# A change to a kernel

A Trainium2 kernel in Tile. Each change is traced through the code before it is run; then its result is given, and at the end why.

## The inputs

From the reference program:

~~~python
D_MODEL = 2048
BATCH = 1
SEQ = 256
DEPTH = 1
N_META = 16
HEAD_DIM = 64
RWKV_HEADS = 16
RWKV_WIDTH = RWKV_HEADS * HEAD_DIM
FOX_HEADS = 16
FOX_WIDTH = FOX_HEADS * HEAD_DIM
DECAY_LORA = 96
AAA_LORA = 96
GATE_LORA = 256
D_FF = -(-8 * D_MODEL // (3 * 256)) * 256
Q_BLOCK = 128
RMS_EPS = 1e-6
GN_EPS = 64e-5
ATTN_SCALE = HEAD_DIM ** -0.5
RWKV_SPLITS = (RWKV_WIDTH, 2 * RWKV_WIDTH, 3 * RWKV_WIDTH,
               3 * RWKV_WIDTH + DECAY_LORA, 3 * RWKV_WIDTH + DECAY_LORA + AAA_LORA)
RWKV_COLS = 3 * RWKV_WIDTH + DECAY_LORA + AAA_LORA + GATE_LORA
FOX_SPLITS = (FOX_WIDTH, 2 * FOX_WIDTH, 3 * FOX_WIDTH)
FOX_COLS = 3 * FOX_WIDTH + FOX_HEADS
N_IN = RWKV_COLS + FOX_COLS + 2 * D_MODEL
kernel_name = 'hybrid_rwkv7_fox_meta_gated_block'
F32 = jnp.float32
_drawn_inputs = setup_inputs
def setup_inputs(seed: int = 0) -> dict:
    key = jax.random.key(seed)
    ks = jax.random.split(key, 24)
    nrm = lambda k, shape, scale: jax.random.normal(k, shape, F32) * scale
    Dp = DEPTH
    return {
        'x': nrm(ks[0], (BATCH, SEQ, D_MODEL), 1.0),
        'meta_tokens': nrm(ks[1], (N_META, D_MODEL), 1.0),
        'norm1_g': 1.0 + nrm(ks[2], (Dp, D_MODEL), 0.05),
        'w_in': nrm(ks[3], (Dp, D_MODEL, N_IN), D_MODEL ** -0.5),
        'rwkv_mu': jax.random.uniform(ks[4], (Dp, RWKV_COLS), F32, 0.0, 1.0),
        'rwkv_w0': jax.random.uniform(ks[5], (Dp, RWKV_WIDTH), F32, -5.0, -1.0),
        'rwkv_w2': nrm(ks[6], (Dp, DECAY_LORA, RWKV_WIDTH), 0.5 * DECAY_LORA ** -0.5),
        'rwkv_a0': nrm(ks[7], (Dp, RWKV_WIDTH), 0.1),
        'rwkv_a2': nrm(ks[8], (Dp, AAA_LORA, RWKV_WIDTH), 0.5 * AAA_LORA ** -0.5),
        'rwkv_g2': nrm(ks[9], (Dp, GATE_LORA, RWKV_WIDTH), GATE_LORA ** -0.5),
        'rwkv_k_k': 0.85 + nrm(ks[10], (Dp, RWKV_WIDTH), 0.05),
        'rwkv_k_a': 1.0 + nrm(ks[11], (Dp, RWKV_WIDTH), 0.05),
        'rwkv_r_k': nrm(ks[12], (Dp, RWKV_HEADS, HEAD_DIM), 0.1),
        'rwkv_gn_w': 1.0 + nrm(ks[13], (Dp, RWKV_WIDTH), 0.05),
        'rwkv_gn_b': nrm(ks[14], (Dp, RWKV_WIDTH), 0.01),
        'fox_q_norm_g': 1.0 + nrm(ks[15], (Dp, HEAD_DIM), 0.05),
        'fox_k_norm_g': 1.0 + nrm(ks[16], (Dp, HEAD_DIM), 0.05),
        'fox_f_bias': jax.random.uniform(ks[17], (Dp, FOX_HEADS), F32, 1.0, 4.0),
        'w_branch_a': nrm(ks[18], (Dp, RWKV_WIDTH, D_MODEL), RWKV_WIDTH ** -0.5),
        'w_branch_b': nrm(ks[19], (Dp, FOX_WIDTH, D_MODEL), FOX_WIDTH ** -0.5),
        'w_o': nrm(ks[20], (Dp, D_MODEL, D_MODEL), D_MODEL ** -0.5),
        'norm2_g': 1.0 + nrm(ks[21], (Dp, D_MODEL), 0.05),
        'w_gate_up': nrm(ks[22], (Dp, D_MODEL, 2 * D_FF), D_MODEL ** -0.5),
        'w_down': nrm(ks[23], (Dp, D_FF, D_MODEL), D_FF ** -0.5),
    }
def setup_inputs(seed=0):
    import zlib
    import numpy as np
    out = dict(_drawn_inputs(seed))
    spreads = {}
    factors = {'rwkv_w2': 6.449,
     'rwkv_a0': 4.238,
     'rwkv_k_k': 21.54,
     'rwkv_k_a': 3.464,
     'rwkv_gn_w': 3.502,
     'rwkv_gn_b': 28.693,
     'fox_q_norm_g': 7.979,
     'fox_k_norm_g': 5.95}
    for name, (base, spread) in spreads.items():
        noise = np.random.default_rng([zlib.crc32(name.encode()), seed]).standard_normal(out[name].shape)
        drawn = base * np.exp(spread * noise) if base else spread * noise
        out[name] = __import__('jax').numpy.asarray(drawn.astype(out[name].dtype))
    for name, factor in factors.items():
        out[name] = (out[name] * factor).astype(out[name].dtype)
    return out
~~~

## The kernel

This version passes the check below. Parts that the changes do not touch are left out, as marked.

~~~python
import math
from contextlib import ExitStack
import concourse.bass as bass
import concourse.tile as tile
from concourse import mybir
from concourse._compat import with_exitstack
from concourse.masks import make_identity
F32 = mybir.dt.float32
F32R = mybir.dt.float32r
I32 = mybir.dt.int32
AF = mybir.ActivationFunctionType
ALU = mybir.AluOpType
AX = mybir.AxisListType
PSUM = bass.MemoryType.PSUM
DRAM = bass.MemoryType.DRAM
P = 128
D = 2048
NMETA = 16
T = 256
L = NMETA + T
HD = 64
MR = HD + NMETA
W = 1024
DFF = 5632
RMS_EPS = 1e-6
GN_EPS = 64e-5
KAPPA = math.exp(-0.5)
NEG = -1.0e30
R1, R2 = 0.703952253, 2.38924456
ROOT = 0.375 * R1
KT = D // P
C_FOX = 3520
C_FL = 6592
C_GATE = 6608
COLS = {}
NCOL = 0
for _n, _k in (("n1", 16), ("mu", 24), ("mu_w", 1), ("mu_a", 1), ("mu_g", 2), ("w0", 8), ("a0", 8), ("k_k", 8),
               ("k_a", 8), ("r_k", 8), ("gn_w", 8), ("gn_b", 8), ("q_g", 1), ("k_g", 1), ("n2", 16)):
    COLS[_n] = NCOL
    NCOL += _k
NLO = 464
RAWB = 4
WB = 4
ZB = 6
MB = 4
EB = 8
GATEB = 3
PSM = 4
WCOLS = 4 * L
PLACE = (0, 16, 24)
APART = (1, 32, 32)
PLACE_T = (8, 16)
SHIFT = 96
LANES = 108
BETWEEN = 2
MIX = 0.47
FAST = list(range(4, 14))
SLOW = [i for i in range(22) if i not in FAST]
ORDER = [SLOW[:4] + [i for pair in zip(FAST, SLOW[4:] + FAST[-1:]) for i in pair],
         SLOW[:1] + [i for pair in zip(FAST, SLOW[1:]) for i in pair] + SLOW[11:]]
# ... lines 61 to 67 stand in the diff
HOP = 3050
SPREAD = 12000
PREP = 5200
LANE = 24000
GAP = 250
HOLD = 3500
LERP = 2800
BIAS = 30000
STEP = 1000
NORM = 6500
SUMS = 3500
X_V = 1900
X_SC = 1600
X_EXP = 1100
X_DIV = 2600
X_PT = 2000
X_PT0 = 4400
Y_SQ = 1400
N_SUM = 2000
N_FIRST = 1800
N_ROOT = 3600
Y_KK = 2900
Y_DECAY = 1400
Y_AB = 6000
Y_MAT = 2900
Y_NEXT = 5200
Y_BONUS = 1200
Y_TRBK = 1400
Y_TRV = 1100
Y_TR0 = 1600
Y_RHS = 1400
Y_U = 1400
Y_XT = 1400
Y_QT = 1200
Y_GN = 1400
FORGET = 14000
SCALES = 2500
@with_exitstack
def hybrid_block(ctx, tc, A, out, dbg=None):
    nc = tc.nc
    dbg = dbg or {}
    x = A["x"][0]
    w_in = A["w_in"][0]
    def dump(name, ap):
        if name in dbg:
            nc.sync.dma_start(dbg[name], ap)
    cp = ctx.enter_context(tc.tile_pool(name="cp", bufs=1))
    wp = ctx.enter_context(tc.tile_pool(name="wp", bufs=1))
    psm = ctx.enter_context(tc.tile_pool(name="psm", bufs=PSM, space=PSUM))
    psa = ctx.enter_context(tc.tile_pool(name="psa", bufs=8 - PSM, space=PSUM))
    dp = ctx.enter_context(tc.tile_pool(name="dp", bufs=1, space=DRAM))
    def main_ps(name):
        return psm.tile([P, 512], F32, tag="main", name=name)
    def aux_ps(name):
        return psa.tile([P, 512], F32, tag="aux", name=name)
    ident = cp.tile([P, P], F32, tag="ident", name="ident")
    make_identity(nc, ident)
    bones = cp.tile([P, P], F32R, tag="bones", name="bones")
    bsum = cp.tile([P, 2], F32, tag="bsum", name="bsum")
    nc.gpsimd.memset(bsum, 0.0)
    mup = cp.tile([P, P], F32, tag="mup", name="mup")
    cmask = cp.tile([P, P], F32, tag="cmask", name="cmask")
    nc.gpsimd.memset(cmask, 0.0)
    nc.gpsimd.affine_select(out=cmask, in_=cmask, compare_op=ALU.is_ge, fill=NEG, base=0,
                            pattern=[[-1, P]], channel_multiplier=1)
    for h in range(2):
        rows = slice(h * HD, (h + 1) * HD)
        nc.gpsimd.memset(bsum[rows, h:h + 1], 1.0)
        nc.gpsimd.memset(mup[rows, :], 1.0)
        for i, op in enumerate((ALU.is_gt, ALU.is_ge)):
            v = mup[rows, i * HD:(i + 1) * HD]
# ... lines 139 to 197 left out
    raw0 = wp.tile([P, 1024], F32, tag="raw", name="raw", bufs=RAWB)
# ... lines 199 to 209 left out
    def xsplit(i, m):
        k = 2 * i + m
        src, sc = (xs[i][:, m, :], vc("n1", k)) if k > 0 else (x0[:, :L], x0[:, L:])
        nc.scalar.activation(xh[:, k, :], src, AF.Copy, scale=sc)
        nc.vector.scalar_tensor_tensor(xl[:, k, :], src, sc, xh[:, k, :].bitcast(F32),
                                       op0=ALU.mult, op1=ALU.subtract)
    def squares(i):
        if i == 0:
            for m, src in enumerate((x0[:, :L], xs[0][:, 1, :])):
                nc.scalar.activation(xsum[:, m, :], src, AF.Square)
            return
        nc.scalar.activation(xs[i], xs[i], AF.Square)
        nc.vector.tensor_tensor(xsum, xsum, xs[i], op=ALU.add)
    def rsqrt_steps(pool, y, x, shape, tag):
        t = shape if pool is None else pool.tile(shape, F32, tag=tag, name=tag)
        nc.vector.tensor_scalar(y.bitcast(I32), x.bitcast(I32), -0.5, 1595932665.0, op0=ALU.mult, op1=ALU.add)
        nc.vector.tensor_tensor(t, y, y, op=ALU.mult)
        nc.vector.scalar_tensor_tensor(t, x, -1.0, t, op0=ALU.mult, op1=ALU.mult)
        nc.vector.scalar_tensor_tensor(y, t, R2, y, op0=ALU.add, op1=ALU.mult)
# ... lines 229 to 231 left out
        nc.vector.scalar_tensor_tensor(t, t, 10.0 / 3.0, t, op0=ALU.add, op1=ALU.mult)
        nc.vector.tensor_scalar(t, t, ROOT, 5.0 * ROOT, op0=ALU.mult, op1=ALU.add)
# ... lines 234 to 238 left out
    def rstd1():
        parts = [et(f"{n}1").bitcast(F32R) for n in ("xqh", "xql")]
        split(*parts, xsum)
        def back():
# ... lines 243 to 246 left out
            nc.vector.tensor_scalar(ms, ps, 1.0 / D, RMS_EPS, op0=ALU.mult, op1=ALU.add)
# ... lines 248 to 258 left out
    def wload(parts, n, between=None, lay=None):
        raw = wp.tile([P, 1024], F32, tag="raw", name="raw", bufs=RAWB)
        wh = wp.tile([P, WCOLS], F32R, tag="wh", name="wh", bufs=WB)
        wl = wp.tile([P, WCOLS], F32R, tag="wl", name="wl", bufs=WB)
        if lay is not None:
            (_, _, shape, ((_, src),)), = parts
            odd, *first = lay
            nc.sync.dma_start(raw.rearrange("p (k c) -> p k c", c=shape[1]), src)
            if odd is None:
                rr = raw.rearrange("p (r c) -> p r c", c=T)
                th, tl = (t.rearrange("p (r c) -> p r c", c=L)[:, :, s:s + T] for t, s in zip((wh, wl), first))
            else:
                rr = raw.rearrange("p (j q c) -> p q j c", q=2, c=shape[1])
                th, tl = ((t if odd else t[:, s:s + 1024]).rearrange("p (q e) -> p q e", q=2)
                          [:, :, odd and s:(odd and s) + 512].rearrange("p q (j c) -> p q j c", c=shape[1])
                          for t, s in zip((wh, wl), first))
            nc.scalar.activation(th, rr, AF.Copy)
            nc.vector.tensor_tensor(tl, rr, th.bitcast(F32), op=ALU.subtract)
            return [(th, tl)]
        res = []
        for prow, c0, shape, srcs in parts:
# ... lines 280 to 283 left out
            kw = {f"d{i}": d for i, d in enumerate(shape)}
            def v(t):
                return t[:prow, c0:c0 + size].rearrange(f"p ({names}) -> p {names}", **kw)
            for sel, src in srcs:
                nc.sync.dma_start(v(raw)[sel], src)
# ... lines 289 to 291 left out
            nc.scalar.activation(wh[:prow, cs_], raw[:prow, cs_], AF.Copy)
            nc.vector.tensor_tensor(wl[:prow, cs_], raw[:prow, cs_], wh[:prow, cs_].bitcast(F32), op=ALU.subtract)
# ... lines 294 to 296 left out
    def kblock(ap):
        return ap.rearrange("(k p) c -> p k c", p=P)
    def mm3(ps, wh, wl, ah, al, first, last):
        nc.tensor.matmul(ps, wh, ah, start=first, stop=False)
        nc.tensor.matmul(ps, wh, al, start=False, stop=False)
# ... lines 302 to 346 left out
    def run(jobs):
        for load, mul in jobs:
# ... lines 349 to 361 left out
    def halves(dst, ps):
        nc.scalar.activation(dst, ps[:, :T], AF.Copy)
        nc.vector.tensor_tensor(dst, dst, ps[:, T:], op=ALU.add)
    def cm_jobs(wap, nk, act, n0, n, post, alloc=main_ps, name="cm", two=True, lay=PLACE):
# ... lines 366 to 368 left out
        def mk(q):
            def load():
                return wload([(P, 0, [kb, cols], [((ALL,), kblock(wap[q * kb * P:(q + 1) * kb * P, :]))])], 1024,
# ... lines 372 to 391 left out
    def lerp(ps, rows, mucol, dst, full, later=None):
# ... lines 393 to 401 left out
        if later is None:
            nc.vector.tensor_tensor(d[:rows, :n], pr, cu, op=ALU.subtract)
        else:
            nc.gpsimd.tensor_tensor(d[:rows, :n], pr, cu, op=ALU.subtract)
        def finish():
            nc.vector.scalar_tensor_tensor(dst, d[:rows, :n], mucol, cu, op0=ALU.mult, op1=ALU.add)
# ... lines 408 to 415 left out
    def split(hi, lo_, src):
        nc.scalar.activation(hi, src, AF.Copy)
        nc.vector.tensor_tensor(lo_, src, hi.bitcast(F32), op=ALU.subtract)
# ... lines 419 to 430 left out
    def lora_jobs():
        box = []
        def mk(q):
            def load():
                raw = raw0 if q == 0 else wp.tile([P, 1024], F32, tag="raw", name="raw", bufs=RAWB)
                wh = wp.tile([P, WCOLS], F32R, tag="wh", name="wh", bufs=WB)
                wl = wp.tile([P, WCOLS], F32R, tag="wl", name="wl", bufs=WB)
                if q > 0:
                    nc.sync.dma_start(raw[:, :2 * NLO], A["lora"][q])
                if 0 < q < 7:
                    xload(q + 1)
                for k in range(2):
                    cs = slice(k * NLO, (k + 1) * NLO)
                    if q == 0 and k == 0:
                        nc.vector.tensor_copy(wh[:, cs], raw[:, cs])
                    xsplit(q, k)
                    if q > 0 or k > 0:
                        nc.scalar.activation(wh[:, cs], raw[:, cs], AF.Copy)
                    nc.vector.tensor_tensor(wl[:, cs], raw[:, cs], wh[:, cs].bitcast(F32), op=ALU.subtract)
# ... lines 450 to 453 left out
            def mul(w):
# ... lines 455 to 459 left out
                for k in range(2):
                    kt = q * 2 + k
                    if q == 0:
                        for i, (w_, x_) in enumerate(((wh, xh), (wh, xl), (wl, xh))):
                            for ps, c0, m, n0, n in outs:
                                nc.tensor.matmul(ps[:m, :n], w_[:, k, c0:c0 + m], x_[:, kt, n0:n0 + n],
# ... lines 466 to 472 left out
                if q == 7:
                    for i, rows in enumerate((96, 112)):
# ... lines 475 to 486 left out
    def lora_post(pw, pa, pg0, pg1):
# ... lines 488 to 490 left out
        split(twh, twl, tw[:96, :L])
        ad = zt_("ad")
        lerp(pa, 96, vc("mu_a")[:96], ad[:96, :L], True)
        split(adh, adl, ad[:96, :L])
        nc.vector.tensor_tensor(fl[flr, :], pa[flr, :L], rsb[flr], op=ALU.mult)
        nc.vector.tensor_scalar(fl[flr, :], fl[flr, :], vc("mu_a")[flr], None, op0=ALU.add)
        for i, pg in enumerate((pg0, pg1)):
# ... lines 498 to 500 left out
            split(sgh[:, i, :], sgl[:, i, :], sg[:, :T])
    def forget_gate():
# ... lines 503 to 507 left out
        nc.vector.scalar_tensor_tensor(fa[flr, :L], fl[flr, :], 0.0, fa[flr, :L], op0=ALU.min, op1=ALU.subtract)
        nc.vector.tensor_tensor_scan(fc[flr, :], ones[flr, 0:1].to_broadcast([16, L]),
                                     fa[flr, :L], 0.0, op0=ALU.mult, op1=ALU.add)
# ... lines 511 to 531 left out
    def head_sums(dst, sqs, name):
# ... lines 533 to 537 left out
        return [(dst[:, 4 * i:4 * i + 4], ps[:, 4 * i:4 * i + 4]) for i in range(2)]
    def head_norms(xs, root, dst, floor, name):
        parts = []
        for m in range(2):
            hi, lo_ = (zt_(f"{n}{name}{m}")[:, :L].bitcast(F32R) for n in ("nh", "nl"))
            split(hi, lo_, xs[m])
# ... lines 544 to 546 left out
        for m in range(2):
            ps = aux_ps(f"{name}{m}")[:, :L]
            for i, part in enumerate(parts[m]):
# ... lines 550 to 563 left out
        for m in range(2):
            nc.vector.tensor_tensor(xs[m], xs[m], zs[m], op=ALU.mult)
            nc.vector.scalar_tensor_tensor(ys[m], xs[m], -3.0, ys[m], op0=ALU.add, op1=ALU.mult)
            nc.vector.scalar_tensor_tensor(dst[:, m, :], ys[m], -0.5, dst[:, m, :], op0=ALU.mult, op1=ALU.mult)
    def rwkv_jobs(g):
# ... lines 569 to 572 left out
        jobs = []
        def post(nm, off, full):
            def f(pss):
                for m in range(2):
                    mc = vc("mu", off // P + g * 2 + m)
                    dst = box[nm]
                    lerp(pss[m], P, mc, dst[:, m, :] if full else dst[:, m, :T], full, box["done"])
            return f
        for nm, off, full in (("k", 1024, True), ("v", 2048, True), ("r", 0, False)):
            n0, n = (0, L) if full else (14, T + 2)
            jobs += cm_jobs(w_in[:, off + c0:off + c0 + 256], KT, xhl, n0, n, post(nm, off, full), name=f"{nm}{g}", lay=APART)
        def load():
            cs_ = slice(c0, c0 + 256)
            return wload([(96, 0, [2, 256], [((ALL, 0), A["rwkv_w2"][0][:, cs_]), ((ALL, 1), A["rwkv_a2"][0][:, cs_])]),
                          (P, 512, [2, 256], [((ALL,), kblock(A["rwkv_g2"][0][:, cs_]))])], 1024)
        def mul(w):
# ... lines 589 to 597 left out
            with tc.manual_schedule(engines={nc.scalar.engine}):
                for m in range(2):
                    nc.scalar.activation(gg[:, m, :], pgs[m], AF.Copy)
                for nm, i, dh, dl, bname in (("sig", 0, twh, twl, "w0"), ("aa", 1, adh, adl, "a0")):
                    dst = box[nm] = et(f"{nm}{g}")
                    for m in range(2):
# ... lines 604 to 606 left out
                        nc.scalar.activation(dst[:, m, :], ps, AF.Sigmoid, bias=vc(bname, 2 * g + m))
                nc.scalar.preload_act_table_set("natural_log_exp_and_others")
            spawn(rwkv_bg(g, box), HOP)
        jobs.append((load, mul))
        return jobs
    def hb(h):
# ... lines 613 to 615 left out
    def bcast(ap, n):
        return ap.unsqueeze(1).to_broadcast([P, n, ap.shape[1]])
    def rwkv_bg(g, box):
# ... lines 619 to 625 left out
        for m in range(2):
            nc.vector.tensor_scalar(kf[:, m, :], ag[:, m, :], 1.0, vi("k_a", m), op0=ALU.subtract, op1=ALU.mult)
        nc.vector.scalar_tensor_tensor(kf, kf, 1.0, kr, op0=ALU.add, op1=ALU.mult)
# ... lines 629 to 636 left out
        yield from head_norms([sq[:, m, :] for m in range(2)], root, kk,
                              lambda x_, ps: nc.vector.tensor_scalar(x_, ps, 1e-24, None, op0=ALU.max), f"ss{g}")
        yield Y_KK
        cs = et(f"cs{g}")
        for m in range(2):
            nc.vector.tensor_tensor_scan(cs[:, m, :], scanm, sg_[:, m, :], 0.0, op0=ALU.mult, op1=ALU.add)
        dd = et(f"dd{g}")
        ex = sg_
        nc.vector.tensor_tensor(ex, cs, sg_, op=ALU.subtract)
# ... lines 646 to 656 left out
        def scaled(i, src):
            body = lambda t: t[:, :, NMETA:].rearrange("p m (c t) -> p m c t", t=HD)
            nc.vector.tensor_tensor(bk[:, :, :, i, :], body(src), body(di), op=ALU.mult)
            nc.vector.tensor_tensor(bk0[:, :, i, 0:NMETA], src[:, :, 0:NMETA], di[:, :, 0:NMETA], op=ALU.mult)
# ... lines 661 to 670 left out
        split(*parts, sq[:, :, :T])
# ... lines 672 to 675 left out
        for m in range(2):
            pss = [aux_ps(f"mat{g}{m}{h}") for h in range(2)]
            for c in range(4):
                for h in range(2):
                    pe_mm(pss[h][:, c * P:(c + 1) * P], bk[hb(h), m, c].rearrange("p x t -> p (x t)"),
                                     ar[hb(h), :, m, tok(c)], start=True, stop=True)
            for h in range(2):
                nc.vector.tensor_tensor(NK[:, h, 4 * m:4 * m + 4, :], pss[h].rearrange("p (c w) -> p c w", w=P),
                                        bcast(mup, 4), op=ALU.mult)
# ... lines 685 to 687 left out
        for m in range(2):
            for h in range(2):
                pe_mm(pss[h][:MR, m * NMETA:(m + 1) * NMETA], bk0[hb(h), m].rearrange("p x t -> p (x t)")[:, :MR],
                      ar[hb(h), 0, m, 0:NMETA], start=True, stop=True)
# ... lines 692 to 710 left out
        for h in range(2):
            for m in range(2):
                nc.gpsimd.tensor_copy(NK[0:HD, h, 4 * m:4 * m + 4, 0:HD],
                                      ar[hb(h), 0, m, NMETA:].rearrange("p (c t) -> p c t", t=HD))
        yield Y_NEXT
        bo = ot(f"bo{g}")
        for m in range(2):
            ps = aux_ps(f"bs{g}{m}")[:, :T]
            for i, part in enumerate(parts):
# ... lines 720 to 722 left out
            nc.gpsimd.tensor_scalar(bo[:, m, :], bo[:, m, :], vi("gn_b", m), None, op0=ALU.add)
# ... lines 724 to 740 left out
        for cc in range(2):
            nc.scalar.activation(SV[HD:, :, cc::2, :].rearrange("p h i d -> p i h d"),
                                 ps[hb(cc), :].rearrange("p (i h d) -> p i h d", h=2, d=HD), AF.Copy)
# ... lines 744 to 759 left out
        for s_ in range(31):
# ... lines 761 to 764 left out
            nc.vector.tensor_tensor(xv, xv, tv, op=ALU.add)
# ... lines 766 to 777 left out
        def step(c, S, BK, SV, NK, X, Y):
# ... lines 779 to 784 left out
            for m, h in mh:
                pe_mm(ps[hb(h), m * HD:(m + 1) * HD], NK[:, h, ii(m), 0:HD], SV[:, h, ii(m), :],
# ... lines 787 to 791 left out
            for m, h in mh:
                pe_mm(ps[hb(h), m * HD:(m + 1) * HD], X[hb(h), ii(m), :], R[hb(h), m, :],
                                 start=True, stop=True)
            if not first:
                psy = aux_ps(f"y{g}{c}")
                for m, h in mh:
                    pe_mm(psy[hb(h), m * HD:(m + 1) * HD], ar[hb(h), 1, m, tok(c)], S0[hb(h), m, :],
# ... lines 799 to 802 left out
            if not last:
                ps = aux_ps(f"s{g}{c}")
                for m, h in mh:
                    pe_mm(ps[hb(h), m * HD:(m + 1) * HD], BK[:, h, ii(m), :], SV[:, h, ii(m), :],
                                     start=True, stop=True)
            if not first:
                for m, h in mh:
                    pe_mm(psy[hb(h), m * HD:(m + 1) * HD], NK[:, h, ii(m), HD:], SV[:, h, ii(m), :],
                          start=False, stop=True, skip=True)
            if not last:
                S2 = st_(f"S{g}{c}")
                dcb = dc[:, :, c + 1:c + 2].to_broadcast([P, 2, HD])
                src = pv2(ps)
                if not first:
                    Sa = st_(f"Sa{g}{c}")
                    nc.vector.tensor_tensor(Sa, src, S0, op=ALU.add)
                    src = Sa
                for h in range(2):
                    nc.vector.tensor_tensor(SVm[0:HD, h, c + 1:c + 6:4, :], src[hb(h)], dcb[hb(h)], op=ALU.mult)
                nc.vector.tensor_tensor(S2, src, dcb, op=ALU.mult)
# ... lines 823 to 855 left out
        nc.vector.tensor_reduce(s1, Y, axis=AX.X, op=ALU.add)
        nc.vector.tensor_scalar(s1, s1, 1.0 / HD, None, op0=ALU.mult)
        nc.vector.tensor_tensor(Y, Y, s1.unsqueeze(2).to_broadcast([P, 8, HD]), op=ALU.subtract)
# ... lines 859 to 861 left out
        nc.vector.tensor_reduce(s2, ysq, axis=AX.X, op=ALU.add)
        nc.vector.tensor_scalar(s1, s2, 1.0 / HD, GN_EPS, op0=ALU.mult, op1=ALU.add)
# ... lines 864 to 870 left out
        for cc in range(2):
            for h in range(2):
                dst = yg[hb(h)].rearrange("p m (e f t) -> p m e f t", f=2, t=HD)[:, :, :, cc, :]
                src = ps[hb(cc), :].rearrange("p (m e h t) -> p m e h t", m=2, e=2, h=2)[:, :, :, h, :]
                if h == cc:
                    nc.scalar.activation(dst, src, AF.Copy)
                else:
                    nc.vector.tensor_copy(dst, src)
        for m in range(2):
            nc.vector.scalar_tensor_tensor(yg[:, m, :], yg[:, m, :], vi("gn_w", m), bo[:, m, :],
                                           op0=ALU.mult, op1=ALU.add)
# ... lines 882 to 890 left out
    def fox_jobs(g):
# ... lines 892 to 895 left out
        jobs = []
# ... lines 897 to 901 left out
        def q_norms(sqs):
            for i, (d, ps) in enumerate(head_sums(hs, sqs, f"fss{g}")):
                nc.vector.tensor_scalar(d, ps, 1.0 / HD, eps1[:, i:i + 1], op0=ALU.mult, op1=ALU.add)
# ... lines 905 to 907 left out
        def k_norms(sqs):
# ... lines 909 to 911 left out
            yield from head_norms(sqs, root, kn,
                                  lambda x_, ps: nc.vector.scalar_tensor_tensor(
                                      x_, ps, 1.0 / HD, epsw, op0=ALU.mult, op1=ALU.add), f"fk{g}")
            ready.append(1)
        def post(dst, n):
            def f(pss):
                sqs = []
                for m in range(2):
                    ps = pss[m]
                    if dst is vv:
                        nc.scalar.activation(dst[:, m, :], ps[:, :n], AF.Copy)
                        continue
                    sq = sqf(m)
                    if dst is qn:
                        halves(dst[:, m, :], ps)
                        nc.scalar.activation(sq[:, :n], dst[:, m, :], AF.Square)
                    else:
                        nc.scalar.activation(sq, ps[:, :n], AF.Square)
                        nc.scalar.activation(dst[:, m, :], ps[:, :n], AF.Copy, scale=qk8)
                    sqs.append(sq)
                if dst is vv:
                    spawn(fox_bg(g, qn, kn, vv, hs, hr, ready), HOP)
                else:
                    spawn((q_norms if dst is qn else k_norms)(sqs), SUMS)
            return f
        for off, dst, n0, n in ((0, qn, NMETA, T), (1024, kn, 0, L), (2048, vv, 0, L)):
            jobs += cm_jobs(w_in[:, off + c0:off + c0 + 256], KT, xhl, n0, n, post(dst, n), name=f"f{off}{g}",
                            lay=PLACE if dst is qn else APART)
        return jobs
    def fox_bg(g, qn, kn, vv, hs, hr, ready):
# ... lines 942 to 959 left out
        def biases(m):
# ... lines 961 to 964 left out
            for h in range(2):
                for t, b_ in enumerate((b1[:, h, :], bias[:, h, :])):
                    nc.gpsimd.tensor_scalar(b_, bias[:, h, :NMETA + (t + 1) * P], cq[:, t, h0 + h:h0 + h + 1],
                                            hs[:, qc(t, m, h)], op0=ALU.add, op1=ALU.mult)
            nc.gpsimd.tensor_tensor(b1[:, :, d0], b1[:, :, d0], cmb, op=ALU.add)
            nc.gpsimd.tensor_tensor(bias[:, :, d1], bias[:, :, d1], cmb, op=ALU.add)
            return b1, bias
        nq = [NMETA + P, L]
        def scores(m, b1, bias):
# ... lines 974 to 976 left out
            for t in range(2):
                for h in range(2):
                    pe_mm(pss[h][:, cq_[t]], qn[hb(h), m, t * P:(t + 1) * P], kn[hb(h), m, :nq[t]],
                          start=True, stop=True)
            for t in range(2):
                n = nq[t]
                for h in range(2):
# ... lines 984 to 986 left out
                    nc.vector.tensor_tensor_reduce(s[:, :n], pss[h][:, cq_[t]], bb, 1.0, -3.0e38, op0=ALU.add,
# ... lines 988 to 996 left out
        for m in range(2):
# ... lines 998 to 1018 left out
            for i in range(3):
                for h in range(2):
                    vs = slice(m * P + h * HD, m * P + (h + 1) * HD)
                    o = po[hb(h), :T]
# ... lines 1023 to 1036 left out
    todo = [(j, b) for j in range(8) for b in range(2)]
# ... lines 1038 to 1044 left out
    def gate_jobs():
        j, b = todo.pop(0)
        def post(pss):
            for m in range(2):
                if gt is None:
# ... lines 1050 to 1052 left out
                    spilled.add((j, b))
# ... lines 1054 to 1062 left out
    while len(todo) > 1:
# ... lines 1064 to 1079 left out
    def split_group(g):
        for dst, src in ((yas, ya), (ybs, yb)):
            gs = slice(2 * g, 2 * g + 2)
            split(dst[:, gs, 0, NMETA:], dst[:, gs, 1, NMETA:], src[:, gs])
    def branch_jobs(j):
# ... lines 1085 to 1088 left out
        jobs = []
        def post(b):
            def f(pss):
                if b == 0:
                    tf = tl.rearrange("p b m t -> p (b m) t")
                    nc.vector.tensor_tensor(tf, tf, bcast(rsb[:, NMETA:], 4), op=ALU.mult)
# ... lines 1095 to 1097 left out
                if b == 1:
                    nc.vector.tensor_tensor(tl[:, 0], tl[:, 0], tl[:, 1], op=ALU.add)
                    split(mgh[:, 2 * j:2 * j + 2, :], mgl[:, 2 * j:2 * j + 2, :], tl[:, 0])
            return f
        for b, (wn, act) in enumerate((("w_branch_a", yas), ("w_branch_b", ybs))):
            jobs += cm_jobs(A[wn][0][:, j * 256:(j + 1) * 256], 8, act, NMETA, T, post(b),
                            alloc=aux_ps, name=f"br{b}{j}", two=False, lay=APART)
        return jobs
    ahead = gate_jobs()
    for g, job in enumerate(ahead):
        run([job])
# ... lines 1109 to 1130 left out
    def sums_of_tokens(sr, name, u0, u1, turned):
        (a11, a21), (a12, a22) = ((u[:, :P], u[:, P:]) for u in (u0, u1))
        sx = sr[:, 1].bitcast(F32)
        if turned:
            for n, x_, y_ in ((0, a21, a22), (1, sx[:, 0], a11)):
                nc.vector.scalar_tensor_tensor(sx[:, n], x_, -1.0, y_, op0=ALU.mult, op1=ALU.subtract)
        else:
            for n, x_, y_, op in ((0, a21, a22, ALU.add), (1, sx[:, 0], a11, ALU.subtract)):
                nc.vector.tensor_tensor(sx[:, n], x_, y_, op=op)
        for n, x_, y_ in ((2, a11, a21), (3, a12, sx[:, 1])):
            nc.vector.tensor_tensor(sx[:, n], x_, y_, op=ALU.subtract)
        yield LATER
        split(sr[:, 0], sr[:, 1], sx)
        d = dp.tile([P, 2, 4, P], F32, tag=name, name=name)
        nc.gpsimd.dma_start(d, sr.bitcast(F32))
        return d
    hsd = []
    def tm_jobs(wap, nk, ah, al, post, name, lay=PLACE_T):
        box = []
        def mk(q):
            def load():
                return wload([(P, 0, [2, 512], [((ALL,), kblock(wap[q * 256:(q + 1) * 256, :]))])], 1024,
                             lay=(None, *lay))
            def mul(w):
# ... lines 1155 to 1157 left out
                end = q == nk // 2 - 1
                for k, t in ((0, 0), (1, 0), (0, 1), (1, 1)):
# ... lines 1160 to 1167 left out
                    if end and k == 1:
# ... lines 1169 to 1171 left out
    for j in range(4):
        js = slice(j * 512, (j + 1) * 512)
        nc.sync.dma_start(hh[:, :, js], x[:, js].rearrange("(t p) c -> p t c", p=P))
        def post(t, ps, j=j, js=js):
            nc.vector.tensor_tensor(hh[:, t, js], ps, hh[:, t, js], op=ALU.add)
# ... lines 1177 to 1182 left out
            for k in range(4 * j, 4 * j + 4):
# ... lines 1184 to 1188 left out
                split(hts[:, k, 0, NMETA:], hts[:, k, 1, NMETA:], tmp)
                tmps.append(tmp)
                if k % 2:
                    sr = wo.tile([P, 2, 4, P], F32R, tag="hs", name=f"hs{k // 2}r", bufs=2)
                    sums = sums_of_tokens(sr, f"hs{k // 2}", *tmps[-2:], True)
                    try:
                        while True:
                            next(sums)
                    except StopIteration as e:
                        hsd.append(e.value)
        run(tm_jobs(A["w_o"][0][:, js], KT, mgh, mgl, post, f"wo{j}"))
    finish_job()
    nc.vector.tensor_reduce(rs2, ss2, axis=AX.X, op=ALU.add)
    ms2 = hp.tile([P, 2], F32, tag="ms2", name="ms2")
    nc.vector.tensor_scalar(ms2, rs2, 1.0 / D, RMS_EPS, op0=ALU.mult, op1=ALU.add)
    rsqrt_small(hp, rs2, ms2, [P, 2], "rst2")
    wo_pool.__exit__(None, None, None)
    mg_pool.__exit__(None, None, None)
    ys_pool.__exit__(None, None, None)
    y_pool.__exit__(None, None, None)
    ap_pool = tc.tile_pool(name="ap", bufs=1, side="right", reuse_waits="tile")
    acp = ap_pool.__enter__()
    NF = DFF // P
    act = {}
    def room(half, j, name, dtype=F32):
        return acp.tile([P, 4, T], dtype, tag=f"{half}{j}", name=name)
    def act_of(j):
        if j not in act:
            act[j] = [room(half, j, f"ac{half}{j}", F32R) for half in "hl"]
        return act[j]
    wgu = A["w_gate_up"][0]
    ssd = {}
    gu_pool = tc.tile_pool(name="gu", bufs=1, reuse_waits="tile")
    gu = gu_pool.__enter__()
    obs = gu.tile([P, 2, P], F32, tag="bu", name="ob")
    for tag, n, dtype, bufs in (("bv", 256, F32, 1), ("fh", 784, F32R, 1), ("fl", 784, F32R, 1), ("ub", 1024, F32, 1),
                                ("hb", 1024, F32, 1), ("fr", 1024, F32, 2)):
        gu.tile([P, n], dtype, tag=tag, name=f"{tag}0", bufs=bufs)
    for t in range(2):
        nc.vector.tensor_copy(obs[:, t], rs2[:, t:t + 1].to_broadcast([P, P]))
    def spread():
        prb = aux_ps("prb")[:, :T]
        for t in range(2):
            pe_tr(prb[:, t * P:(t + 1) * P], obs[:, t], ident)
        nc.vector.tensor_copy(rsb2, prb)
        return
        yield
    spawn(spread(), SPREAD)
    def home(t):
        return t.rearrange("p (a n c) -> p a n c", a=2, n=4)
    homes = [home(gu.tile([P, 1024], F32R, tag=f"home{i}", name=f"home{i}")) for i in (2, 3, 0, 1)]
    homes = homes[2:] + homes[:2]
    for j in PLAIN[-2:]:
        homes += [home(room(half, j, f"home{half}{j}", F32R).rearrange("p m c -> p (m c)")) for half in "hl"]
    def gates_of(j):
        return room(*(("l", BLOCK[-1]) if j == PLAIN[-2] else ("h", j)), f"gates{j}")
    def plain_jobs(j):
        gs = []
        rb = bcast(rsb2, 4)
        def post_gate(pss):
            g = gates_of(j)
            gs.append(g)
            for m in range(4):
                halves(g[:, m], pss[m])
            def rest():
                nc.vector.tensor_tensor(g, g, rb, op=ALU.mult)
                yield LATER
                nc.scalar.activation(g, g, AF.Silu)
            spawn(rest(), LATER)
        def post_up(pss):
            ub = gu.tile([P, 4, T], F32, tag="ub", name=f"ub{j}")
            for m in range(4):
                halves(ub[:, m], pss[m])
            def rest():
                nc.vector.tensor_tensor(ub, ub, gs[0], op=ALU.mult)
                yield LATER
# ... lines 1265 to 1276 stand in the diff
        return (cm_jobs(wgu[:, j * 512:(j + 1) * 512], KT, hts, NMETA, T, post_gate, name=f"gt{j}")
                + cm_jobs(wgu[:, DFF + j * 512:DFF + (j + 1) * 512], KT, hts, NMETA, T, post_up, alloc=aux_ps if j == PLAIN[-1] else main_ps, name=f"up{j}"))
    def token(i, k, t):
        at = NMETA + t * P
        return tuple(hts[:, 2 * i + k, a, at:at + P] for a in range(2))
    def block_jobs(j):
        gbs = []
        def group(col, post, name):
            box = []
            def mk(i):
                src = wgu[i * 256:(i + 1) * 256, col + j * 512:col + (j + 1) * 512]
                first, end = i == 0, i == KT // 2 - 1
                raws = []
# ... lines 1290 to 1301 stand in the diff
                    w = [wp.tile([P, WCOLS], F32R, tag=t, name=t, bufs=WB)[:, c:c + 1024]
                         for t, c in zip(("wh", "wl"), PLACE_T)]
                    split(*w, raws[0])
                    return w
                def product(at, a, w, n, opens=False, closes=False):
                    o = box[0][at]
                    hi, lo_ = (x_[:, n * 256:(n + 1) * 256] for x_ in w)
                    nc.tensor.matmul(o, a[0], hi, start=first and opens, stop=False, skip_group_check=True)
                    nc.tensor.matmul(o, a[1], hi, start=False, stop=False, skip_group_check=True)
                    nc.tensor.matmul(o, a[0], lo_, start=False, stop=end and closes, skip_group_check=True)
                    slot(3 * 256 / 2.4)
                def s_of(n):
                    return tuple(homes[i][:, a, n, :] for a in range(2))
                def mul0(w):
                    if first:
                        b = [aux_ps(f"{name}{n}") for n in range(4)]
# ... lines 1318 to 1330 stand in the diff
            return [mk(i) for i in range(KT // 2)]
# ... lines 1332 to 1338 stand in the diff
                nc.vector.tensor_tensor(o, a, b, op=ALU.add)
        def post_gate(ps):
            gb = gates_of(j).rearrange("p (t m) c -> p t (m c)", t=2)
            gbs.append(gb)
            sums(gb, ps, f"bg{j}")
            def rest():
                for t in range(2):
                    nc.scalar.activation(gb[:, t], gb[:, t], AF.Silu, scale=rs2[:, t:t + 1])
                return
                yield
            spawn(rest(), 2 * LATER)
        def post_up(ps):
            hb = gu.tile([P, 2, 512], F32, tag="hb", name=f"hb{j}")
            sums(hb, ps, f"bh{j}")
            def turn():
                nc.vector.tensor_tensor(hb, hb, gbs[0], op=ALU.mult)
                yield FOLD
                pts = [aux_ps(f"bt{j}{b}") for b in range(2)]
                for b, pt in enumerate(pts):
                    for m in range(2):
                        for t in range(2):
                            c = (2 * b + m) * P
                            pe_tr(pt[:, m * T + t * P:m * T + (t + 1) * P], hb[:, t, c:c + P], ident)
                yield LATER
                for b, pt in enumerate(pts):
                    split(*(t[:, 2 * b:2 * b + 2] for t in act_of(j)), pt.rearrange("p (m t) -> p m t", m=2))
            spawn(turn(), LATER)
        return [group(0, post_gate, f"bg{j}"), group(DFF, post_up, f"bh{j}")]
    def nudge(w):
        lo_ = w[0][1]
        while len(lo_.shape) > 2:
            lo_ = lo_[:, 0]
        nc.gpsimd.tensor_copy(hp.tile([P, 1], F32, tag="nudge", name="nudge"), lo_[:, 0:1].bitcast(F32))
    firm = tc.manual_schedule(engines={e.engine for e in (nc.tensor, nc.vector, nc.scalar, nc.gpsimd, nc.sync)})
    firm.__enter__()
# ... lines 1374 to 1383 stand in the diff
        w = load()
        queue.append((mul, w))
        if len(queue) > AHEAD:
            mul, v = queue.pop(0)
            mul(v)
# ... lines 1389 to 1395 stand in the diff
    drain()
    firm.__exit__(None, None, None)
    wdn = A["w_down"][0]
    fast = FAST
    def tokens(i, k, t):
        return [a[:, 2 * (i % 2) + k, t * P:(t + 1) * P] for a in act_of(i // 2)]
    finish_job()
    gu_pool.__exit__(None, None, None)
    ht_pool.__exit__(None, None, None)
    dn_pool = tc.tile_pool(name="dnp", bufs=1, reuse_waits="tile")
    dn = dn_pool.__enter__()
    sst = dn.tile([P, len(fast), 2, 3, P], F32R, tag="sst", name="sst")
    hh = dn.tile([P, 2, D], F32, tag="hh", name="hh2")
    def sums_of(i):
        nc.gpsimd.dma_start(sst[:, fast.index(i)], ssd[i][:, :, :3])
        for a, t in enumerate(tokens(i, 0, 1)):
            nc.gpsimd.dma_start(t, ssd[i][:, a, 3])
    def a_of(i, k, t):
        return tokens(i, k, t)
    def s_of(i, n):
        return a_of(i, 0, 1) if n == 3 else tuple(sst[:, fast.index(i), a, n, :] for a in range(2))
    def rows(ap):
        return ap.rearrange("p (r c) -> p r c", c=T)
    def product(ps, a, w, half, first, last):
        o = ps.rearrange("p (a c) -> p a c", a=2)
        hi, lo_ = (x_[:, 2 * half:2 * half + 2] for x_ in w)
        nc.tensor.matmul(o, a[0], hi, start=first, stop=False)
        nc.tensor.matmul(o, a[1], hi, start=False, stop=False)
        nc.tensor.matmul(o, a[0], lo_, start=False, stop=last)
        slot(3 * 512 / 2.4)
    def split_tiles():
        return [wp.tile([P, WCOLS], F32R, tag=t, name=t, bufs=WB).rearrange("p (r c) -> p r c", c=L)[:, :, s:s + T]
                for t, s in zip(("wh", "wl"), PLACE_T)]
    def slow_jobs(i, cg, cs, end):
        def mk(x_):
            def load():
                j = 2 * cg + x_
                return wload([(P, 0, [2, 512], [((ALL,), kblock(wdn[i * 256:(i + 1) * 256, j * 512:(j + 1) * 512]))])],
                             1024, lay=(None, *PLACE_T))
            def mul(w):
                if not cs:
                    cs.extend(main_ps(f"dn{cg}{n}") for n in range(4))
                first = i == ORDER[cg][0]
                for t in range(2):
                    for k in range(2):
                        product(cs[2 * t + x_], a_of(i, k, t), w[0], k, first and k == 0, end and k == 1)
                    if end:
                        post(cg, t, x_, cs[2 * t + x_])
            return load, mul
        return [mk(0), mk(1)]
    def fetch(i, cg):
        q = dn.tile([P, 2, 1024], F32, tag="q", name=f"q{cg}{i}", bufs=2)
        for k in range(2):
            nc.sync.dma_start(q[:, k, :], wdn[i * 256 + k * P:i * 256 + (k + 1) * P, cg * 1024:(cg + 1) * 1024])
        return q
    def fast_jobs(i, cg, q, cs, ps, end):
        ts = []
        def tile_of():
            ts.append(dn.tile([P, 2, 512], F32, tag="tt", name="tt", bufs=2))
            return ts[-1]
        def half_split(src, n=4):
            w = split_tiles()
            split(*(t[:, :n] for t in w), rows(src)[:, :n])
            return w
        def load0():
            w = half_split(q[:, 0], 2)
            nc.vector.tensor_tensor(tile_of(), q[:, :, 512:], q[:, 0].rearrange("p (x c) -> p x c", x=2),
                                    op=ALU.subtract)
            return w
        def load1():
            w = half_split(q[:, 1])
            t = tile_of()
            nc.vector.tensor_tensor(t[:, 0], q[:, 1, 512:], ts[0][:, 0], op=ALU.subtract)
            nc.vector.tensor_tensor(t[:, 1], q[:, 1, :512], t[:, 0], op=ALU.subtract)
# ... lines 1470 to 1475 left out
        def mul0(w):
            if not ps:
                ps.extend(aux_ps(f"dnp{cg}{n}") for n in range(4))
            product(ps[0], a_of(i, 0, 0), w, 0, first, end)
        def mul1(w):
            product(cs[1], s_of(i, 3), w, 1, False, False)
            product(cs[0], a_of(i, 1, 0), w, 0, False, False)
        def mul2(w):
            product(ps[1], s_of(i, 0), w, 0, first, end)
            product(ps[3], s_of(i, 2), w, 1, first, end)
        def mul3(w):
            product(ps[2], s_of(i, 1), w, 0, first, end)
            product(cs[2], a_of(i, 1, 1), w, 1, False, False)
            if end:
                sums_of_products(cg, ps)
        return [(load0, mul0), (load1, mul1), (load2, mul2), (load3, mul3)]
    def scaled(t, o, x_):
        nc.vector.scalar_tensor_tensor(o, x_, rs2[:, t:t + 1], o, op0=ALU.mult, op1=ALU.add)
    def sums_of_products(cg, ps):
        p1, p5, p6, p7 = ps
        h11, h12, h21, h22 = (hh[:, t, (2 * cg + x_) * 512:(2 * cg + x_ + 1) * 512] for t in range(2) for x_ in range(2))
        u = dn.tile([P, 512], F32, tag="u", name=f"u{cg}", bufs=1)
        nc.scalar.activation(u, p1, AF.Copy)
        nc.vector.tensor_tensor(u, p6, u, op=ALU.add)
        for o, x_ in ((h11, p1), (h12, p5), (h12, u)):
            scaled(0, o, x_)
        nc.vector.tensor_tensor(u, p7, u, op=ALU.add)
        for o, x_ in ((h22, p5), (h21, u), (h22, u)):
            scaled(1, o, x_)
    def post(cg, t, x_, ps):
        j = 2 * cg + x_
# ... lines 1507 to 1529 left out
    for cg in range(2):
        cs, ps = [], []
        for i in ORDER[cg]:
            if i in QUICK[cg]:
                at = quads.index((i, cg)) + 1
                if at < len(quads):
                    got[quads[at]] = fetch(*quads[at])
# ... lines 1537 to 1598 left out
~~~

## The check

Each version is built for the chip and then run in the instruction-level simulator with its race detector on. The run must end, and the outputs must be finite and agree with the reference within bounds. A version can fail by a data race, a semaphore race, a deadlock, NaN or inf, wrong values, a read of memory that it has not written, or a refusal by the build. The simulator fills memory that was never written with NaN and refuses most reads of bytes that still belong to an earlier tile. Tile gives a tile its slot at its first write; tiles of one tag take their slots in the order in which the code first writes them, while other ready work may be reordered; a deadlock over slots is found when the kernel is built. The race detector takes semaphore waits and drains, with what follows from them, as order. Queue order serves between TensorE's matmuls and transposes, except in the row-tile case below; on another engine it does not order a compute instruction's write after an earlier compute instruction's read, whatever the distance. It also counts as data races, when nothing orders them, two engines on one PSUM bank and 32-partition quadrant, reads included; two matmuls from different row tiles of one tiling mode into one bank and quadrant; and two Pool instructions in which different Q7 cores both read or both write the same 16 partitions, the cores being counted from each operand's start partition. A wait on an engine's compute instruction covers its earlier compute instructions. Most reads of SBUF or PSUM bytes last written under another tensor's name are refused, padding included.

## Change 1, to the kernel above

~~~diff
--- before.py
+++ after.py
@@ -61,7 +61,7 @@
 QUICK = [FAST[:-1], FAST]
 PLAIN = list(range(8))
 BLOCK = list(range(8, 11))
-STARTS = (6, 23, 42, 59, 78, 95)
+SPANS = ((8, 26), (28, 45), (47, 64), (66, 83), (85, 102), (104, 120))
 FOLD = 6000
 AHEAD = 3
 LATER = 2500
@@ -1265,12 +1265,9 @@
                 split(*act_of(j), ub)
                 for i in range(2):
                     if 2 * j + i in FAST:
-                        yield LATER
+                        yield (i + 1) * LATER
                         shape = "p (a n c) -> p a n c"
-                        if i == 0 and j < PLAIN[-2]:
-                            sr = room("l", BLOCK[-1], f"ss{2 * j + i}r", F32R).rearrange("p m c -> p (m c)")
-                        else:
-                            sr = gu.tile([P, 1024], F32R, tag="hb", name=f"ss{2 * j + i}r")
+                        sr = room("l", BLOCK[-1], f"ss{2 * j + i}r", F32R).rearrange("p m c -> p (m c)")
                         ssd[2 * j + i] = yield from sums_of_tokens(sr.rearrange(shape, a=2, n=4), f"ss{2 * j + i}",
                                                                    ub[:, 2 * i], ub[:, 2 * i + 1], False)
             spawn(rest(), LATER)
@@ -1290,12 +1287,14 @@
                 def load0():
                     raw = gu.tile([P, 1024], F32, tag="fr", name="fr", bufs=2)
                     raws.append(raw)
-                    nc.sync.dma_start(raw.rearrange("p (k c) -> p k c", c=512), kblock(src))
+                    rn = raw.rearrange("p (n c) -> p n c", c=256)
+                    for k, to in enumerate((rn[:, 0::3], rn[:, 1:3])):
+                        nc.sync.dma_start(to, src[k * P:(k + 1) * P, :].rearrange("p (x c) -> p x c", x=2))
                     w = [gu.tile([P, 784], F32R, tag=t, name=t)[:, c:c + 768] for t, c in zip(("fh", "fl"), PLACE_T)]
-                    split(*w, raw[:, 256:])
-                    b12, b11, b22, b21 = (raw[:, n * 256:(n + 1) * 256] for n in range(4))
-                    for o, x_, y_, op in ((b11, b11, b12, ALU.subtract), (b12, b22, b12, ALU.subtract),
-                                          (b22, b22, b11, ALU.add), (b21, b21, b22, ALU.subtract)):
+                    split(*w, raw[:, :768])
+                    b11, b21, b22, b12 = (raw[:, n * 256:(n + 1) * 256] for n in range(4))
+                    nc.vector.tensor_tensor(rn[:, 0::3], rn[:, 0::2], bcast(b12, 2), op=ALU.subtract)
+                    for o, x_, y_, op in ((b22, b22, b11, ALU.add), (b21, b21, b22, ALU.subtract)):
                         nc.vector.tensor_tensor(o, x_, y_, op=op)
                     return w
                 def load1():
@@ -1318,13 +1317,13 @@
                         box.append({n: b[c // 2][:, (c % 2) * 256:(c % 2 + 1) * 256]
                                     for c, n in enumerate(("p1", "c12", "c11", None, "p7", "p5", "p6", "c21"))})
                     product("p1", token(i, 0, 0), w, 0, True)
-                    product("c12", s_of(3), w, 1, False, True)
-                    product("c11", token(i, 1, 0), w, 2, True, True)
+                    product("c12", s_of(3), w, 2, False, True)
+                    product("c11", token(i, 1, 0), w, 1, True, True)
                 def mul1(w):
-                    product("p7", s_of(2), w, 0, True)
-                    product("p5", s_of(0), w, 1, False, True)
+                    product("p7", s_of(2), w, 3, True)
+                    product("p5", s_of(0), w, 0, False, True)
                     product("p6", s_of(1), w, 2, True)
-                    product("c21", token(i, 1, 1), w, 3, False, True)
+                    product("c21", token(i, 1, 1), w, 1, False, True)
                     if end:
                         post(box[0])
                 return [(load0, mul0), (load1, mul1)]
@@ -1332,7 +1331,7 @@
         def sums(dst, ps, name):
             u, v = (gu.tile([P, 256], F32, tag=n, name=f"{name}{n}") for n in ("bu", "bv"))
             def at(t, x_):
-                return dst[:, t, 256 * (1 - x_):256 * (2 - x_)]
+                return dst[:, t, 256 * x_:256 * (x_ + 1)]
             nc.scalar.activation(u, ps["p1"], AF.Copy)
             for o, a, b in ((at(0, 0), ps["c11"], u), (u, ps["p6"], u), (v, ps["p5"], u), (at(0, 1), ps["c12"], v),
                             (u, ps["p7"], u), (at(1, 0), ps["c21"], u), (at(1, 1), ps["p5"], u)):
@@ -1374,10 +1373,12 @@
     plain = [job for j in PLAIN for job in plain_jobs(j)]
     groups = [g for j in BLOCK for g in block_jobs(j)]
     todo, at = [], 0
-    for n, g in zip(STARTS, groups):
-        for i, job in enumerate(job for block in g for job in block):
-            todo += plain[at:n + i] + [job]
-            at = n + i
+    for (n, end), g in zip(SPANS, groups):
+        jobs = [job for block in g for job in block]
+        spare = [p for p in range(end, n, -1) if p % 8][1:2 * (end - n + 1 - len(jobs)):2]
+        for p, job in zip([p for p in range(n, end + 1) if p not in spare], jobs):
+            todo += plain[at:p] + [job]
+            at = p
     todo += plain[at:]
     queue, loads = [], list(zip(homes, hsd))
     for n, (load, mul) in enumerate(todo):
@@ -1389,7 +1390,7 @@
         if loads and isinstance(w[0], tuple):
             if n > 1:
                 nudge(w)
-            if n % 2 or n == 0 or n > STARTS[0]:
+            if n % 2 or n == 0 or n > SPANS[0][0]:
                 nc.gpsimd.dma_start(*loads.pop(0))
     for mul, v in queue:
         mul(v)
~~~

### Trace

1. The diff, hunk by hunk.
 - Constants: `STARTS` becomes `SPANS`, six (start, end) pairs that place the six block groups among the plain jobs.
 - `rest()` in `post_up`: every `sr` now comes from `room("l", BLOCK[-1], ...)` (tag `l10`, one slot); the tag `hb` is no longer used for it. The wait becomes `(i + 1) * LATER`.
 - `load0`: two DMAs into interleaved 256-column pieces of `raw`, a split of `raw[:, :768]`, and one two-block subtract in place.
 - `mul0`, `mul1`: new weight indices 2, 1, 3, 0, 2, 1.
 - `sums`: columns `256 * x_` instead of `256 * (1 - x_)`.
 - Scheduling loop: positions and `spare`. The `n > SPANS[0][0]` test governs home loads.

2. `load0`, data. `rn[:, 0::3]` is pieces 0 and 3, and row block 0 with x = 0, 1 puts b11 in 0 and b12 in 3. `rn[:, 1:3]` gets b21 and b22. The names `b11, b21, b22, b12` match. The first split holds b11, b21, b22 at n = 0, 1, 2. `c12` with `s_of(3)` used b22 and now takes n = 2; `c11` used b21 and now takes n = 1. Both agree. Slices end at 16 + 768 = 784, the width of `fl`.

3. `load0`, the in-place subtract. Do the writes destroy `b12` before it is read? The output pieces are 0 and 3, the inputs pieces 0 and 2, minus piece 3 twice. Block 0 writes only piece 0. Block 1 writes piece 3 at the element it has just read. It is fp32 `tensor_tensor`, which the Trainium skill's VectorE page gives 1x mode only, so no second port writes a far half early. The result is piece 0 = b11-b12 and piece 3 = b22-b12. Then piece 2 = b22 + (b11-b12), and piece 1 = b21 minus that. `mul1` takes p7 with 3, p5 with 0, p6 with 2, c21 with 1: each gets the same matrix as before. Closed.

4. `sums`. The names were column-swapped before and the destination was swapped too. Both are now natural, so `gb` and `hb` keep the same column order. Start flags and bank sharing (`b[c // 2]`) are untouched.

5. Tag `l10`. Its tenants are the `sr` tiles for i = 4..13, `gates6`, and `acl10`. A plain tensor has 8 jobs (2 row blocks of 512 columns each), so up5 ends at plain 95, gt6 at 103, up6 at 111. One plain job is 8 x 320 = 2560 ns of slot time. The second `sr` is finished about 7 x 2500 = 17500 ns after its post, while 8 plain jobs alone are 20480 ns. So `sr` 10 and 11 precede `gates6`. `gates6` is last read by the `ub` product, before `sr` 12. `acl10` comes after position 120. Closed.

6. Positions. For (28, 45), `spare` is [44, 42] and job 15 stands at 45. For (66, 83), spare is [82, 79] and job 15 at 83. For (104, 120), the list is 119, 118, ... and the slice `[1:2:2]` gives [118]. Jobs 0..13 stand at 104..117, job 14 at 119 and job 15 at 120, that is, after plain 119 and before plain 120. Formerly the last job stood at 95 + 15 = 110.

7. Homes in `h6`, `l6`, `h7`, `l7`. `homes[5]` is `l6` and is read by jobs 10 and 11 of the last group, at 114 and 115, after up6's post. `split(*act_of(6), ub)` comes two `LATER` after that post, at about 5000 ns. Does the VectorE write to `l6` wait for matmuls whose weights are loaded behind it? Slot time from the post: job 8 ends at 960, plain 112 at 3520, job 9 at 4800. The split is therefore emitted inside plain 113. With `AHEAD = 3`, the loads are out up to three entries past plain 113: job 10, plain 114, job 11. The needed weights stand ahead of the split, so TensorE can reach job 11 and free `l6`. The margin is thin but it closes. `homes[6]` (`h7`) is last read at 117, before `gates7` is written at plain 119.

8. Aux PSUM banks between groups. `aux` has 8 - 4 = 4 slots. A block group uses four, and `turn()` needs two more for `bt` at LATER + FOLD = 8500 ns after its up group. From job 15 at 45 to the next group's job 0 at 47 there are two plain jobs, 5120 ns. Job 0 ends at 6080 and plain 47 at 8640. Does `bt` find slots? `mul0` of job 0 first writes only `b[0]` and `b[1]`; `b[2]` and `b[3]` are first written by `mul1`. The `bt` transposes come at about 8640, before job 1, and take the two free slots. Their split, one LATER on, needs only work already emitted, so it frees them and job 1 can go on. Close, but no cycle is shown. The span ending at 83 has the same distances.

9. Aux banks after the last group. Job 15 stands directly before plain 120, which is the first job of up7. For j = 7 the code says `alloc=aux_ps if j == PLAIN[-1] else main_ps`. `post_up` reads `pss[m]` for m in 0..3, and `halves` uses both 256-column halves of each, so up7 holds four full banks. Each job covers only two of 16 row blocks, so all four stay open from plain 120 until the post after plain 127. They are freed by no other instruction.

10. The `turn()` of block 10 against those banks. Job 15's `post` reads the group's four banks at once in `sums`, so up7 can take them. `turn` multiplies `hb` at 2500 ns, yields `FOLD`, and at 8500 ns emits `pe_tr(pt[...], hb[...], ident)` into `aux_ps(f"bt{j}{b}")`. By then plain 120, 121 and 122 (7680 ns) are emitted and plain 123 is under way. All four aux slots belong to up7. The transpose waits for a release by up7's `halves`, which wait for the matmuls of plain 123 to 127. Those come later on TensorE, whose order is fixed by `firm = tc.manual_schedule(...)` including `nc.tensor`. The cycle is closed: transpose, slot, `halves`, later matmul, transpose.

11. Is there an escape? The allocation lines in `cm_jobs` and the body of `spawn` are left out, but the accumulators must live over all eight jobs, and the delay of 8500 ns lies well inside up7's 20480 ns. Emission before plain 120 would need no delay at all. In the former schedule, position 110 left ten plain jobs before plain 120, so `bt` was free long before. The skill's PSUM page gives 8 banks in all, and the pools use them as 4 + 4, so there is no spare bank.

12. Weighing. The arithmetic, the weight indices, the column order and the `l10` order all close. The tight places at `l6` and at the two middle turns close by their distances. The last span does not: its `turn` falls inside up7, which owns every aux slot. That is a slot cycle on every schedule, and the expected failure is a deadlock found at the build.

Verdict before the run: it deadlocks (chance of passing: 10 in 100).

### Result

The version deadlocked.

~~~text
DeadlockException: Deadlock detected!
Tile wh_14920 (needed by I-14923, InstActivation from kernel.py::275) is waiting for a slot of tag 'wh' (without tag= or offset=, a tile's tag is its name) of pool 'wp' (bufs=4); all of that tag's slots are held by wh_14815, wh_14843, wh_14866, wh_14888.
Tile bt100_14899 (needed by I-14901, InstMatmult from kernel.py::321) is waiting for a slot of tag 'aux' of pool 'psa' (bufs=4); all of that tag's slots are held by up7_0_14820, up7_1_14821, up7_2_14822, up7_3_14823.
Tile raw_15083 (needed by I-15086, InstDMACopy from kernel.py::266) is waiting for a slot of tag 'raw' (without tag= or offset=, a tile's tag is its name) of pool 'wp' (bufs=4); all of that tag's slots are held by raw_14919, raw_15025, raw_15037, raw_15059.
If the tiles on a line above must be live at the same time, raise bufs= for their tag or give some of them another tag.
  line 1596, in kernel: with _tile.TileContext(nc) as tc:
~~~

## Trying a fix

Steps 9 and 10 found it: `bt100_14899` waits for an `aux` slot while `up7_0_14820` to `up7_3_14823` hold all four; the `wh` and `raw` lines follow. `bt` must not wait for `up7`; `main`, used by `up0` to `up6`, serves without moving `SPANS`.

~~~diff
--- before.py
+++ after.py
@@ -1273,5 +1273,5 @@
             spawn(rest(), LATER)
         return (cm_jobs(wgu[:, j * 512:(j + 1) * 512], KT, hts, NMETA, T, post_gate, name=f"gt{j}")
-                + cm_jobs(wgu[:, DFF + j * 512:DFF + (j + 1) * 512], KT, hts, NMETA, T, post_up, alloc=aux_ps if j == PLAIN[-1] else main_ps, name=f"up{j}"))
+                + cm_jobs(wgu[:, DFF + j * 512:DFF + (j + 1) * 512], KT, hts, NMETA, T, post_up, name=f"up{j}"))
     def token(i, k, t):
         at = NMETA + t * P
~~~

The `halves` of `gt7` are emitted with plain 119, so `up7` finds four `main` slots. The two `bt` tiles then need only the banks that `sums` has read. The new risk is that the `dn0` tiles wait for the `halves` of `up7` in `main`; those are emitted before the down jobs, so no cycle follows. PSUM stays 4 + 4. A race or wrong value hidden by the failed build remains possible. Chance of passing: 84 in 100.

The patched version passed the check.

The run confirms that giving `up7` the default `main` banks ends the slot cycle; the patched version was not run on a chip. It cures the fault, and all of change 1 stays. Given up is the pool split for the last plain tensor: the `dn0` tiles now share `main` with `up7`, so their first matmuls wait for its `halves`. Ending the last span earlier is another place to mend. That the `halves` of `gt7` come with plain 119, and those of `up7` before the down jobs, rests on left-out lines of `cm_jobs`; the run only shows that no cycle is left.

## Why change 1 failed

The rule: a tile that finds no free slot of its tag waits for a release, and that release must not depend on work queued behind the waiter in a fixed engine order. Here the four `aux` slots and the order that `firm` holds close the cycle. Before the change, job 15 stood at 110, ten plain jobs (25600 ns) ahead of up7; `turn()` needs 8500 ns, and 11000 up to the split that frees its banks.

On a chip. The build stops while the instructions are being ordered, so no program exists and nothing reaches a chip.

The trace in hindsight. The trace's verdict was right. Steps 9 and 10 decided it, and both hold: the message confirms that up7 held all four banks, though it does not print which plain job was under way.

Steps 7 to 10 rest partly on the left-out bodies of `slot`, `spawn` and `cm_jobs`. The patched version keeps `SPANS` as the change set it and passes, so neither the middle turns of step 8, with two plain jobs before the next group, nor the thin place at `l6` in step 7 stopped it.

To carry over. When a change moves jobs in a fixed engine order, add up the delay of the deferred work each one spawns. Check that the slots its tiles wait for are released by work that does not stand behind it in that order, or give the group that holds them slots of another tag.
